# A change to a kernel

A Trainium2 kernel in Tile for eight cores. Each change is traced through the code before it is run; then its result is given, and at the end why.

## The inputs

From the reference program:

~~~python
D_MODEL = 2048
BATCH = 1
SEQ = 512
DEPTH = 2
N_MIXERS = 2
N_SSD_LAYERS = (DEPTH + 1) // 2
N_SB_LAYERS = DEPTH // 2
PLE_DIM = 256
SSD_EXPAND = 2
SSD_D_INNER = SSD_EXPAND * D_MODEL
SSD_HEAD_DIM = 64
SSD_N_HEADS = SSD_D_INNER // SSD_HEAD_DIM
SSD_N_GROUPS = 8
SSD_HEADS_PER_GROUP = SSD_N_HEADS // SSD_N_GROUPS
SSD_D_STATE = 128
SSD_D_CONV = 4
SSD_CHUNK = 128
SSD_CONV_DIM = SSD_D_INNER + 2 * SSD_N_GROUPS * SSD_D_STATE
SSD_IN_DIM = SSD_D_INNER + SSD_CONV_DIM + SSD_N_HEADS
SB_HEAD_DIM = 128
SB_N_HEADS = D_MODEL // SB_HEAD_DIM
SB_WIDTH = SB_N_HEADS * SB_HEAD_DIM
SB_QBLOCK = 128
NORM_EPS = 1e-6
GATED_NORM_EPS = 1e-5
kernel_name = "ssd_stickbreaking_interleaved_ple"
_drawn_inputs = setup_float32
def setup_float32(seed: int = 0) -> dict:
    key = jax.random.key(0)
    ks = jax.random.split(key, 24)
    f32 = jnp.float32
    nrm = lambda k, shape, sc: jax.random.normal(k, shape, f32) * sc
    dt0 = jnp.exp(jax.random.uniform(ks[7], (N_SSD_LAYERS, SSD_N_HEADS), f32)
                  * (math.log(0.1) - math.log(0.001)) + math.log(0.001))
    return {
        "x": nrm(ks[0], (BATCH, SEQ, D_MODEL), 1.0),
        "p": nrm(ks[1], (DEPTH, BATCH, SEQ, PLE_DIM), 1.0),
        "norm_w": 1.0 + nrm(ks[2], (DEPTH, D_MODEL), 0.02),
        "ssd_in_w": nrm(ks[3], (N_SSD_LAYERS, D_MODEL, SSD_IN_DIM), D_MODEL ** -0.5),
        "ssd_conv_w": nrm(ks[4], (N_SSD_LAYERS, SSD_D_CONV, SSD_CONV_DIM), SSD_D_CONV ** -0.5),
        "ssd_conv_b": nrm(ks[5], (N_SSD_LAYERS, SSD_CONV_DIM), 0.02),
        "ssd_dt_bias": dt0 + jnp.log(-jnp.expm1(-dt0)),
        "ssd_a_log": jnp.log(jax.random.uniform(ks[8], (N_SSD_LAYERS, SSD_N_HEADS), f32, 1.0, 16.0)),
        "ssd_d": 1.0 + nrm(ks[9], (N_SSD_LAYERS, SSD_N_HEADS), 0.02),
        "ssd_gnorm_w": 1.0 + nrm(ks[10], (N_SSD_LAYERS, SSD_D_INNER), 0.02),
        "ssd_out_w": nrm(ks[11], (N_SSD_LAYERS, SSD_D_INNER, D_MODEL), SSD_D_INNER ** -0.5),
        "sb_in_w": nrm(ks[12], (N_SB_LAYERS, D_MODEL, 4 * SB_WIDTH), D_MODEL ** -0.5),
        "sb_qn_w": 1.0 + nrm(ks[13], (N_SB_LAYERS, SB_HEAD_DIM), 0.02),
        "sb_kn_w": 1.0 + nrm(ks[14], (N_SB_LAYERS, SB_HEAD_DIM), 0.02),
        "sb_out_w": nrm(ks[15], (N_SB_LAYERS, SB_WIDTH, D_MODEL), SB_WIDTH ** -0.5),
        "ple_norm_w": 1.0 + nrm(ks[16], (DEPTH, D_MODEL), 0.02),
        "ple_gate_w": nrm(ks[17], (DEPTH, D_MODEL, D_MODEL), D_MODEL ** -0.5),
        "ple_proj_w": nrm(ks[18], (DEPTH, PLE_DIM, D_MODEL), 0.5 * PLE_DIM ** -0.5),
    }
def setup_float32(seed=0):
    import zlib
    import numpy as np
    out = dict(_drawn_inputs(seed))
    spreads = {}
    factors = {'ssd_conv_b': 2.789,
     'ssd_d': 5.352,
     'ssd_gnorm_w': 4.082,
     'sb_qn_w': 8.0,
     'sb_kn_w': 8.0,
     'ple_norm_w': 8.0}
    for name, (base, spread) in spreads.items():
        noise = np.random.default_rng([zlib.crc32(name.encode()), seed]).standard_normal(out[name].shape)
        drawn = base * np.exp(spread * noise) if base else spread * noise
        out[name] = __import__('jax').numpy.asarray(drawn.astype(out[name].dtype))
    for name, factor in factors.items():
        out[name] = (out[name] * factor).astype(out[name].dtype)
    return out
def setup_inputs():
    return {k: jnp.asarray(v).astype(jnp.bfloat16) for k, v in setup_float32(0).items()}
~~~

## The kernel

This version passes the check below.

~~~python
from concourse import bass, mybir
from concourse.masks import make_identity
BF = mybir.dt.bfloat16
F32 = mybir.dt.float32
ACT = mybir.ActivationFunctionType
ALU = mybir.AluOpType
GROUPS = [list(range(8))]
NCH = 4
L = 128
D = 2048
KT = 16
EPS = 1e-6
GEPS = 1e-5
ORDER = ""
SPIN = 40
class Queue:
    def __init__(self, steps, engine, name, depend, marks, group=1):
        self.steps, self.engine, self.name, self.group = steps, engine, name, group
        self.depend, self.marks = depend, marks
    def __getattr__(self, fn):
        def call(*args, mark=None, after=None, **kw):
            def go():
                done = getattr(self.engine, fn)(*args, **kw)
                if mark:
                    self.marks[mark] = done
                if after:
                    self.depend(done, self.marks[after])
            self.add(go)
        return call
    def add(self, f):
        last = self.steps[-1] if self.steps else None
        if last is None or last[0] != self.name or len(last[1]) >= self.group:
            last = (self.name, [])
            self.steps.append(last)
        last[1].append(f)
def input_shard_spec():
    ax = ("core_a", "core_b", "hbm")
    return {
        "x": (None, None, ax),
        "norm_w": (None, ax),
        "p": ("core_a", None, ("core_b", "hbm"), None),
        "ssd_dt_bias": (None, ax),
        "ssd_a_log": (None, ax),
        "ssd_d": (None, ax),
        "ssd_gnorm_w": (None, ax),
        "ssd_out_w": (None, None, ax),
        "sb_out_w": (None, None, ax),
        "ple_norm_w": (None, ax),
        "ple_gate_w": (None, None, ax),
        "ple_proj_w": (None, None, ax),
    }
def bc_in(ap, n):
    p, m = ap.shape
    return ap.unsqueeze(2).to_broadcast([p, m, n])
def bc_mid(ap, n):
    p, m = ap.shape
    return ap.unsqueeze(1).to_broadcast([p, n, m])
def kernel(tc, ins, outs):
    nc = tc.nc
    ins = {k: v[tuple(slice(None) for _ in v.shape)] for k, v in ins.items()}
    V, S, P, T, SP = nc.vector, nc.scalar, nc.gpsimd, nc.tensor, nc.sync
    pid_sp = nc.sync.partition_id()
    pid_ac = nc.scalar.partition_id()
    x = ins["x"][0]
    in_w = ins["ssd_in_w"][0]
    sb_w = ins["sb_in_w"][0]
    out = outs[0][0]
    P0_cm = tc.tile_pool(name="keep", bufs=1)
    P0 = P0_cm.__enter__()
    work_cm = tc.tile_pool(name="work", bufs=2)
    work = work_cm.__enter__()
    ps_mm_cm = tc.tile_pool(name="psmm", bufs=4, space=bass.MemoryType.PSUM)
    ps_mm = ps_mm_cm.__enter__()
    ps_tp_cm = tc.tile_pool(name="pstp", bufs=2, space=bass.MemoryType.PSUM)
    ps_tp = ps_tp_cm.__enter__()
    ps_sm_cm = tc.tile_pool(name="pssm", bufs=2, space=bass.MemoryType.PSUM)
    ps_sm = ps_sm_cm.__enter__()
    def mm(shape):
        return ps_mm.tile(shape, F32, name="mm", tag="mm")
    def tpp(shape):
        return ps_tp.tile(shape, BF, name="tp", tag="tp")
    def smp(shape):
        return ps_sm.tile(shape, F32, name="sm", tag="sm")
    def f520(nm):
        return work.tile([128, 520], F32, name=nm, tag="f520", bufs=8)
    def b512(nm):
        return work.tile([128, 512], BF, name=nm, tag="b512", bufs=8)
    def f256(nm):
        return work.tile([128, 256], F32, name=nm, tag="f256", bufs=5)
    def b256(nm):
        return work.tile([128, 256], BF, name=nm, tag="b256", bufs=5)
    def heads(ap):
        return ap.rearrange("p (h d) -> p h d", h=8)
    ygat = [P0.tile([128, 8, 4, L], BF, name=f"ygat{c}") for c in range(NCH)]
    agp = [P0.tile([128, 2, 8, 129], F32, name=f"agp{i}") for i in range(2)]
    agat = [agp[c // 2][:, c % 2] for c in range(NCH)]
    bgat = [P0.tile([128, 8, 129], F32, name=f"bgat{c}")[:] for c in range(NCH)]
    ogat = [ygat[c][:, :, 0:2, :] for c in range(NCH)]
    W_out = P0.tile([128, 32, 256], BF, name="W_out")
    W_pr = P0.tile([128, 4, 256], BF, name="W_pr")
    W_g0 = P0.tile([128, KT, 256], BF, name="W_g0")
    W_x = P0.tile([128, KT, 512], BF, name="W_x")
    W_bc = P0.tile([128, 2, KT, 128], BF, name="W_bc")
    W_z = P0.tile([128, KT, 512], BF, name="W_z")
    W_dt = P0.tile([128, 2, 64], BF, name="W_dt")
    W_vg = W_x
    W_qk = [P0.tile([128, 8, 512], BF, name="W_qk0")[:], W_bc[:].rearrange("p a k c -> p (a k c)").rearrange("p (k c) -> p k c", c=512)]
    wz = W_z[:].rearrange("p k c -> p (k c)").rearrange("p (a k c) -> p a k c", a=2, c=256)
    W_so, W_g1 = wz[:, 0], wz[:, 1]
    h = P0.tile([128, NCH, 256], F32, name="h")
    pgat = h[:].bitcast(BF).rearrange("p c (l f) -> p (c l) f", l=2)
    p_sb = P0.tile([128, 256], BF, name="p_sb")
    dgat = P0.tile([128, 8, 36], F32, name="dgat")
    dsum = P0.tile([128, 36], F32, name="dsum")
    sq4 = P0.tile([128, 4], F32, name="sq4")
    rx4 = P0.tile([128, 4], F32, name="rx4")
    xs = P0.tile([128, NCH, 256], BF, name="xs")
    pph = P0.tile([128, 2 * NCH, 256], BF, name="pph")
    ident = P0.tile([128, 128], BF, name="ident")
    one_bf = P0.tile([1, 128], BF, name="one_bf")
    qk_w = P0.tile([128, 1], F32, name="qk_w")
    U_bf = P0.tile([128, 128], BF, name="U_bf")
    SL_bf = P0.tile([128, 128], BF, name="SL_bf")
    mats = P0.tile([128, 3, 128], F32, name="mats")
    nhalf = P0.tile([128, 8], F32, name="nhalf")
    pad = P0.tile([128, 1], F32, name="pad")
    halfc = P0.tile([128, 1], F32, name="halfc")
    cols = P0.tile([128, 64], F32, name="cols")
    rows24 = P0.tile([128, 24], F32, name="rows24")
    diagD = P0.tile([128, 4, 128], BF, name="diagD")
    rb = P0.tile([128, 512], F32, name="rb")
    xpre = P0.tile([128, 6, 259], BF, name="xpre")
    dec = [heads(f520("dec")[:].bitcast(BF)[:, 0:1024]) for c in range(NCH)]
    stf = P0.tile([128, 512], F32, name="stf")
    stage = P0.tile([40, 128], BF, name="stage")
    nstage = P0.tile([4, 128], BF, name="nstage")
    srow = P0.tile([1, 24], BF, name="srow")
    dt = P0.tile([128, NCH * 8], F32, name="dt")
    adt = P0.tile([128, NCH * 8], F32, name="adt")
    ex = P0.tile([128, 3, NCH * 8], F32, name="ex")
    dv = P0.tile([128, 4, NCH * 8], F32, name="dv")
    ea = P0.tile([128, 8], F32, name="ea")
    kT = P0.tile([128, 2, 512], BF, name="kT")
    vv = P0.tile([128, NCH, 256], BF, name="vv")
    order_cm = tc.manual_schedule()
    order_cm.__enter__()
    sbv = sb_w.rearrange("(k p) (j c) -> p k j c", p=128, j=4)
    cw, cb = ins["ssd_conv_w"][0], ins["ssd_conv_b"]
    NW0, NW1, PN, GN, CW, CB, QN = 0, 2, 4, 8, 12, 36, 42
    def row(c0, n):
        return stage[c0 - 4:c0 - 4 + n, :]
    def depend(late, early):
        tc.add_manual_dep(late.ins, early.ins.name, mybir.DependencyInfo(mybir.DependencyClass.Sync, mybir.DependencyReason.DATA), reason="transfers in order of need")
    def load_x(q, k0, k1):
        return SP.dma_start(
            out=W_x[:, k0:k1, q * 256:(q + 1) * 256],
            in_=in_w[k0 * 128:k1 * 128, bass.ds(pid_sp * 512 + 4096 + q * 256, 256)].rearrange("(k p) c -> p k c", p=128),
        )
    SP.dma_start(out=xs[:], in_=x.rearrange("(c p) f -> p c f", p=128))
    S.dma_start(out=nstage[:], in_=ins["norm_w"].rearrange("l (k p) -> (l k) p", p=128))
    P.dma_start(out=srow[:, 0:8], in_=ins["ssd_dt_bias"])
    P.dma_start(out=srow[:, 8:16], in_=ins["ssd_a_log"])
    P.dma_start(out=srow[:, 16:24], in_=ins["ssd_d"])
    SP.dma_start(out=W_dt[:], in_=in_w[bass.ds(pid_sp * 256, 256), 10240:10304].rearrange("(j p) c -> p j c", p=128))
    load_x(0, 0, 8)
    SP.dma_start(out=row(PN, 4), in_=ins["ple_norm_w"].rearrange("l (k p) -> (l k) p", p=128))
    SP.dma_start(out=row(GN, 4), in_=ins["ssd_gnorm_w"][0].rearrange("(k p) -> k p", p=128))
    for t in range(4):
        S.dma_start(out=row(CW + 4 * t, 4), in_=cw[t, bass.ds(pid_ac * 512, 512)].rearrange("(k p) -> k p", p=128))
    S.dma_start(out=row(CW + 16, 4), in_=cw[:, bass.ds(pid_ac * 128 + 4096, 128)])
    S.dma_start(out=row(CW + 20, 4), in_=cw[:, bass.ds(pid_ac * 128 + 5120, 128)])
    SP.dma_start(out=row(QN, 1), in_=ins["sb_qn_w"])
    SP.dma_start(out=row(QN + 1, 1), in_=ins["sb_kn_w"])
    SP.dma_start(out=row(CB, 4), in_=cb[0, bass.ds(pid_sp * 512, 512)].rearrange("(k p) -> k p", p=128))
    SP.dma_start(out=row(CB + 4, 1), in_=cb[:, bass.ds(pid_sp * 128 + 4096, 128)])
    SP.dma_start(out=row(CB + 5, 1), in_=cb[:, bass.ds(pid_sp * 128 + 5120, 128)])
    load_x(0, 8, 16)
    def load_rest(after):
        depend(load_x(1, 0, 8), after)
        load_x(1, 8, 16)
        for i in range(2):
            SP.dma_start(out=W_bc[:, i], in_=in_w[:, bass.ds(pid_sp * 128 + 8192 + 1024 * i, 128)].rearrange("(k p) c -> p k c", p=128))
        for q in range(2):
            SP.dma_start(
                out=W_z[:, q * 8:(q + 1) * 8, :],
                in_=in_w[q * 1024:(q + 1) * 1024, bass.ds(pid_sp * 512, 512)].rearrange("(k p) c -> p k c", p=128),
            )
        for q in range(4):
            SP.dma_start(
                out=W_out[:, q * 8:(q + 1) * 8, :],
                in_=ins["ssd_out_w"][0, q * 1024:(q + 1) * 1024, :].rearrange("(k p) c -> p k c", p=128),
            )
        SP.dma_start(out=W_pr[:], in_=ins["ple_proj_w"].rearrange("l (k p) c -> p (l k) c", p=128))
        SP.dma_start(out=p_sb[:], in_=ins["p"][0, 0])
        for q in range(2):
            SP.dma_start(out=W_g0[:, q * 8:(q + 1) * 8, :], in_=ins["ple_gate_w"][0, q * 1024:(q + 1) * 1024, :].rearrange("(k p) c -> p k c", p=128))
        for j in range(2):
            SP.dma_start(out=W_qk[0][:, :, j * 256:(j + 1) * 256], in_=sbv[:, 0:8, j, bass.ds(pid_sp * 256, 256)])
    def load_vg():
        for j in range(2):
            SP.dma_start(out=W_vg[:, :, j * 256:(j + 1) * 256], in_=sbv[:, :, 2 + j, bass.ds(pid_sp * 256, 256)])
    def load_k():
        for j in range(2):
            SP.dma_start(out=W_qk[1][:, :, j * 256:(j + 1) * 256], in_=sbv[:, 8:16, j, bass.ds(pid_sp * 256, 256)])
    def load_tail():
        for q in range(2):
            SP.dma_start(out=W_so[:, q * 8:(q + 1) * 8, :], in_=ins["sb_out_w"][0, q * 1024:(q + 1) * 1024, :].rearrange("(k p) c -> p k c", p=128), after=f"mix{2 * q + 1}")
        for q in range(2):
            SP.dma_start(out=W_g1[:, q * 8:(q + 1) * 8, :], in_=ins["ple_gate_w"][1, q * 1024:(q + 1) * 1024, :].rearrange("(k p) c -> p k c", p=128), after=f"ple{2 * q + 1}")
    make_identity(nc, ident[:])
    V.memset(nhalf[:], -0.5)
    V.memset(halfc[:], 0.5)
    V.memset(mats[:], 1.0)
    V.memset(one_bf[:], 1.0)
    V.memset(U_bf[:], 0.0)
    P.affine_select(out=mats[:, 0, :], in_=mats[:, 0, :], pattern=[[1, 128]], compare_op=ALU.is_ge, fill=0.0, base=0, channel_multiplier=-1)
    P.affine_select(out=mats[:, 1, :], in_=mats[:, 1, :], pattern=[[-1, 128]], compare_op=ALU.is_gt, fill=0.0, base=0, channel_multiplier=1)
    tps = tpp([128, 4])
    T.transpose(tps[:], nstage[:], ident[0:4, 0:4])
    V.tensor_copy(cols[:, 0:4], tps[:])
    def tapcol(t, j):
        i = CW + (4 * t + j if j < 4 else 16 + 4 * (j - 4) + t)
        return cols[:, i:i + 1]
    cc_cm = tc.collective(
        replica_groups=GROUPS,
        shared_outs=[t[:] for t in (*ygat, *agp, dgat)] + bgat + [pgat],
        sems=7 * NCH + 2,
    )
    cc = cc_cm.__enter__()
    sems = iter(cc.sems)
    def bcast(dst, src, pat, form="repeat"):
        sem = next(sems)
        def go():
            inc = cc.remote_dma_broadcast_einops(dst, src, remote_sem=sem, **{form: pat})
            cc.wait_inc(sem, inc, acquire=[dst])
        if isinstance(P, Queue):
            P.add(go)
        else:
            go()
    def rstd_of(dst, src, n, scale, eps):
        m = work.tile([128, 8], F32, name="rst", tag="rst", bufs=4)
        V.tensor_scalar(m[:, 0:n], src, scale, eps, op0=ALU.mult, op1=ALU.add)
        P.tensor_tensor(out=dst, in0=m[:, 0:n], in1=nhalf[:, 0:n], op=ALU.pow)
    def send_sq(sq):
        pay = work.tile([128, 129], F32, name="pay", tag="pay", bufs=4)
        junk = b256("junk")
        S.activation(junk[:], sq, ACT.Square, accum_out=pay[:, 128:129])
        return pay
    def send_rows(pay, src, wcol, gat, n=129):
        pt = tpp([128, 2, 128])
        for j in range(2):
            T.transpose(pt[:, j, :], src[:, j * 128:(j + 1) * 128], ident[:])
        V.tensor_tensor(pay[:, 0:128].bitcast(BF).rearrange("p (j t) -> p j t", j=2), pt[:], bc_in(cols[:, wcol:wcol + 2], 128), op=ALU.mult)
        bcast(gat[:, :, 0:n], pay[:, 0:n], "R p f -> S p R f")
    def recv_rstd(c, gat, scale, eps, nm):
        ssum = work.tile([128, 1], F32, name="ssum", tag="ssum")
        V.tensor_reduce(ssum[:], gat[c][:, :, 128:129].rearrange("p r o -> p (r o)"), axis=mybir.AxisListType.X, op=ALU.add)
        r = work.tile([128, 1], F32, name=nm, tag=nm, bufs=4)
        rstd_of(r[:], ssum[:], 1, scale, eps)
        return r
    def hview(gat, c, kk):
        return gat[c][:, kk // 2, (kk % 2) * 64:(kk % 2) * 64 + 64].bitcast(BF)
    dps = smp([128, NCH, 64])
    dpay = f520("dpay")[:, 0:288].rearrange("p (d f) -> p d f", d=8)
    for c in range(NCH):
        pay = work.tile([128, 129], F32, name="pay", tag="pay", bufs=4)
        send_rows(pay, xs[:, c, :], NW0, agat[c], 128)
        for j in range(2):
            T.matmul(dps[:, c, :], lhsT=pay[:, j * 64:(j + 1) * 64].bitcast(BF), rhs=W_dt[:, j, :], start=(j == 0), stop=(j == 1))
    for c in range(NCH):
        junk = b256("junk")
        S.activation(junk[:], xs[:, c, :], ACT.Square, accum_out=sq4[:, c:c + 1])
    V.tensor_copy(dpay[:, :, 0:32].rearrange("p d (c h) -> p d c h", c=NCH), dps[:].rearrange("p c (d h) -> p d c h", d=8))
    V.tensor_copy(dpay[:, :, 32:36], bc_mid(sq4[:], 8))
    bcast(dgat[:], dpay, "R p S f -> S p R f", "rearrange")
    load_rest(P.memset(pad[:], 0.0))
    spp = mm([128, 512])
    for i in range(SPIN):
        T.matmul(spp[:, 0:128], lhsT=U_bf[:], rhs=U_bf[:], start=True, stop=True)
    steps = []
    V, S, P, SP = (Queue(steps, e, n, depend, {}) for e, n in ((V, "V"), (S, "S"), (P, "P"), (SP, "D")))
    T = Queue(steps, T, "T", depend, {}, 4)
    SP.marks = V.marks
    def setup_cols():
        V.tensor_copy(U_bf[:], mats[:, 0, :])
        V.tensor_copy(SL_bf[:], mats[:, 1, :])
        V.memset(xpre[:, :, 0:3], 0.0)
        tps = tpp([128, 40])
        T.transpose(tps[:], stage[:], ident[0:40, 0:40])
        V.tensor_copy(cols[:, 4:44], tps[:])
        V.tensor_scalar(qk_w[:], cols[:, QN:QN + 1], cols[:, QN + 1:QN + 2], 128.0 ** -0.5, op0=ALU.mult, op1=ALU.mult)
        rps = smp([128, 24])
        T.matmul(rps[:], lhsT=one_bf[:], rhs=srow[:], start=True, stop=True)
        V.tensor_copy(rows24[:], rps[:])
        for j in range(4):
            P.tensor_tensor(out=diagD[:, j, :].rearrange("p (a d) -> p a d", a=2), in0=ident[:].rearrange("p (a d) -> p a d", a=2), in1=bc_in(rows24[:, 16 + 2 * j:18 + 2 * j], 64), op=ALU.mult)
    rx = [rx4[:, c:c + 1] for c in range(NCH)]
    def norm_rows():
        V.tensor_reduce(dsum[:], dgat[:].rearrange("p r f -> p f r"), axis=mybir.AxisListType.X, op=ALU.add)
        rstd_of(rx4[:], dsum[:, 32:36], 4, 1.0 / D, EPS)
        dg = f520("dg")[:, 0:512].rearrange("p (c t) -> p c t", c=NCH)
        V.tensor_tensor(dg, bc_mid(ident[:], NCH), bc_in(rx4[:], 128), op=ALU.mult)
        ps = smp([128, 512])
        T.matmul(ps[:], lhsT=mats[:, 2, :], rhs=dg, start=True, stop=True)
        S.activation(rb[:], ps[:], ACT.Copy)
    def decays():
        dv0 = dv[:, 0, :].rearrange("p (c h) -> p c h", c=NCH)
        V.tensor_tensor(dv0, dsum[:, 0:32].rearrange("p (c h) -> p c h", c=NCH), bc_in(rx4[:], 8), op=ALU.mult)
        V.tensor_tensor(dv0, dv0, bc_mid(rows24[:, 0:8], NCH), op=ALU.add)
        S.activation(dv[:, 1, :], dv[:, 0, :], ACT.Abs)
        S.activation(dv[:, 2, :], dv[:, 1, :], ACT.Exp, scale=-1.0)
        S.activation(dv[:, 3, :], dv[:, 2, :], ACT.Ln, bias=1.0)
        S.activation(ea[:], rows24[:, 8:16], ACT.Exp)
        V.scalar_tensor_tensor(dt[:], dv[:, 0, :], 0.0, dv[:, 3, :], op0=ALU.max, op1=ALU.add)
        V.scalar_tensor_tensor(adt[:].rearrange("p (c h) -> p c h", c=NCH), dt[:].rearrange("p (c h) -> p c h", c=NCH), -1.0, bc_mid(ea[:], NCH), op0=ALU.mult, op1=ALU.mult)
    def decay_cols():
        exs = smp([128, 3, NCH * 8])
        for i in range(3):
            T.matmul(exs[:, i, :], lhsT=mats[:, i, :], rhs=adt[:], start=True, stop=True)
        S.activation(ex[:], exs[:], ACT.Exp)
    def decay_mat(c):
        rh = f520("rh")[:].bitcast(BF)[:, 0:1024]
        rh3 = heads(rh)
        P.tensor_tensor(out=rh3, in0=bc_mid(U_bf[:], 8), in1=bc_in(adt[:, c * 8:(c + 1) * 8], 128), op=ALU.mult)
        for q in range(2):
            sg = smp([128, 4, 128])
            T.matmul(sg[:], lhsT=SL_bf[:], rhs=rh3[:, q * 4:(q + 1) * 4, :], start=True, stop=True)
            S.activation(dec[c][:, q * 4:(q + 1) * 4, :], sg[:], ACT.Exp)
    xbc = {}
    zs = {}
    accs = {}
    def xproj(hf, j):
        t0 = hf * 256
        if hf not in xbc:
            xbc[hf] = work.tile([128, 6, 256], BF, name="xbc", tag="xbc", bufs=2)
        ps = mm([128, 256])
        for k in range(KT):
            w = W_x[:, k, j * 128:(j + 1) * 128] if j < 4 else W_bc[:, j - 4, k, :]
            T.matmul(ps[:], lhsT=w, rhs=agp[hf][:, :, k // 2, (k % 2) * 64:(k % 2) * 64 + 64].bitcast(BF), start=(k == 0), stop=(k == KT - 1))
        accs[hf, j] = ps
    def conv(hf, j):
        t0 = hf * 256
        ps = accs[hf, j]
        if hf == 1:
            V.tensor_copy(xpre[:, j, 0:3], xpre[:, j, 256:259])
        V.tensor_tensor(xpre[:, j, 3:259], ps[:], rb[:, t0:t0 + 256], op=ALU.mult)
        acc = f256("acc")
        S.activation(acc[:], xpre[:, j, 3:259], ACT.Identity, scale=tapcol(3, j), bias=cols[:, CB + j:CB + j + 1])
        for t in range(3):
            V.scalar_tensor_tensor(acc[:], xpre[:, j, t:t + 256], tapcol(t, j), acc[:], op0=ALU.mult, op1=ALU.add)
        accs[hf, j] = acc
    def silu(hf, j):
        S.activation(xbc[hf][:, j, :], accs[hf, j][:], ACT.Silu)
    def zproj(c):
        ps = mm([128, 512])
        for k in range(KT):
            T.matmul(ps[:], lhsT=hview(agat, c, k), rhs=W_z[:, k, :], start=(k == 0), stop=(k == KT - 1))
        z = b512("z")
        S.activation(z[:], ps[:], ACT.Silu, scale=rx[c])
        zs[c] = z
    def send_p():
        pp_ = tpp([128, 2, 128])
        for j in range(2):
            T.transpose(pp_[:, j, :], p_sb[:, j * 128:(j + 1) * 128], ident[:])
        pT = b256("pT")
        S.activation(pT[:].rearrange("p (j t) -> p j t", j=2), pp_[:], ACT.Copy)
        bcast(pgat, pT[:], "R p f -> S p R f")
    def embed(lc):
        ps = smp([128, 256])
        for j in range(2):
            T.matmul(ps[:], lhsT=pgat[:, lc, j * 128:(j + 1) * 128], rhs=W_pr[:, (lc // NCH) * 2 + j, :], start=(j == 0), stop=(j == 1))
        S.activation(pph[:, lc, :], ps[:], ACT.Copy, scale=0.5)
    stb = {}
    def scan_chunk(c):
        hf, o = c // 2, (c % 2) * 128
        xb = xbc[hf]
        dt_c = dt[:, c * 8:(c + 1) * 8]
        sp = smp([128, 128])
        T.matmul(sp[:], lhsT=xb[:, 4, o:o + 128], rhs=xb[:, 5, o:o + 128], start=True, stop=True)
        pt = tpp([128, 5, 128])
        for j in range(5):
            T.transpose(pt[:, j, :], xb[:, j, o:o + 128], ident[:])
        scm = b256("scm")
        V.tensor_tensor(scm[:, 0:128], sp[:], U_bf[:], op=ALU.mult)
        M = dec[c]
        V.tensor_tensor(M, dec[c], bc_mid(scm[:, 0:128], 8), op=ALU.mult)
        xdt = b512("xdt")
        V.tensor_tensor(heads(xdt[:]), pt[:, 0:4, :].rearrange("p j (a d) -> p (j a) d", a=2), bc_in(dt_c, 64), op=ALU.mult)
        if c < NCH - 1:
            Bt = b256("Bt")
            S.activation(Bt[:, 0:128], pt[:, 4, :], ACT.Copy)
            xde = b512("xde")
            P.tensor_tensor(out=heads(xde[:]), in0=heads(xdt[:]), in1=bc_in(ex[:, 1, c * 8:(c + 1) * 8], 64), op=ALU.mult)
        yd = mm([128, 512])
        for j in range(4):
            T.matmul(yd[:, j * 128:(j + 1) * 128], lhsT=xb[:, j, o:o + 128], rhs=diagD[:, j, :], start=(j == 0), stop=False, skip_group_check=True)
        for hh in range(8):
            T.matmul(yd[:, hh * 64:(hh + 1) * 64], lhsT=M[:, hh, :], rhs=xdt[:, hh * 64:(hh + 1) * 64], start=False, stop=(hh == 7), skip_group_check=True)
        y = b512("y")
        if c > 0:
            yo = mm([128, 512])
            T.matmul(yo[:], lhsT=xb[:, 5, o:o + 128], rhs=stb[c][:], start=True, stop=True)
            t1 = f520("t1")[:, 0:512]
            V.tensor_tensor(heads(t1), heads(yo[:]), bc_in(ex[:, 0, c * 8:(c + 1) * 8], 64), op=ALU.mult)
            V.tensor_tensor(t1, t1, yd[:], op=ALU.add)
            V.tensor_tensor(y[:], t1, zs[c][:], op=ALU.mult)
        else:
            V.tensor_tensor(y[:], yd[:], zs[c][:], op=ALU.mult)
        yn = b512("yn")
        gss = work.tile([128, 1], F32, name="gss", tag="gss")
        S.activation(yn[:], y[:], ACT.Square, accum_out=gss[:])
        if c < NCH - 1:
            if c > 0:
                P.tensor_tensor(out=heads(stf[:]), in0=heads(stf[:]), in1=bc_in(ex[:, 2, c * 8:(c + 1) * 8], 64), op=ALU.mult)
            cs = mm([128, 512])
            T.matmul(cs[:], lhsT=Bt[:, 0:128], rhs=xde[:], start=True, stop=True)
            nb = b512("stb")
            if c == 0:
                S.activation(nb[:], cs[:], ACT.Copy)
                V.tensor_copy(stf[:], cs[:])
            else:
                V.tensor_tensor(stf[:], stf[:], cs[:], op=ALU.add)
                S.activation(nb[:], stf[:], ACT.Copy)
            stb[c + 1] = nb
        rg = work.tile([128, 1], F32, name="rg", tag="rg")
        rstd_of(rg[:], gss[:], 1, 1.0 / 512, GEPS)
        V.tensor_scalar(yn[:], y[:], rg[:], None, op0=ALU.mult)
        pt2 = tpp([128, 4, 128])
        for j in range(4):
            T.transpose(pt2[:, j, :], yn[:, j * 128:(j + 1) * 128], ident[:])
        yp = b512("yp")[:].rearrange("p (j t) -> p j t", j=4)
        V.tensor_tensor(yp, pt2[:], bc_in(cols[:, GN:GN + 4], 128), op=ALU.mult)
        bcast(ygat[c][:], yp, "R p b t -> S p R b t")
    def send_h(c, wcol, gat):
        hb = b256("hb")
        V.tensor_copy(hb[:], h[:, c, :])
        pay = send_sq(h[:, c, :])
        send_rows(pay, hb[:], wcol, gat[c])
    def out_proj0(c):
        ps = mm([128, 256])
        for kk in range(32):
            T.matmul(ps[:], lhsT=ygat[c][:, kk // 4, kk % 4, :], rhs=W_out[:, kk, :], start=(kk == 0), stop=(kk == 31))
        V.tensor_tensor(h[:, c, :], ps[:], xs[:, c, :], op=ALU.add, mark=f"mix{c}")
        send_h(c, PN, agat)
    def gate(c, W_g):
        rh = recv_rstd(c, agat, 4.0 / D, 4.0 * EPS, "rgate")
        ps = mm([128, 256])
        for kk in range(KT):
            T.matmul(ps[:], lhsT=hview(agat, c, kk), rhs=W_g[:, kk, :], start=(kk == 0), stop=(kk == KT - 1))
        th = f256("th")
        S.activation(th[:], ps[:], ACT.Tanh, scale=rh[:])
        return th
    def gate0(c):
        th = gate(c, W_g0)
        V.scalar_tensor_tensor(th[:], th[:], 1.0, pph[:, c, :], op0=ALU.add, op1=ALU.mult)
        V.tensor_tensor(h[:, c, :], h[:, c, :], th[:], op=ALU.add, mark=f"ple{c}")
        send_h(c, NW1, bgat)
    qTs, gsl = {}, {}
    def in_proj1(c):
        r = recv_rstd(c, bgat, 1.0 / D, EPS, "rsb")
        qk = mm([128, 512])
        for kk in range(KT):
            T.matmul(qk[:], lhsT=hview(bgat, c, kk), rhs=W_qk[kk // 8][:, kk % 8, :], start=(kk == 0), stop=(kk == KT - 1))
        ss4 = work.tile([128, 4], F32, name="ss4", tag="ss4")
        junk = b512("junk5")
        for i in range(4):
            S.activation(junk[:, i * 128:(i + 1) * 128], qk[:, i * 128:(i + 1) * 128], ACT.Square, scale=r[:], accum_out=ss4[:, i:i + 1])
        vg = mm([128, 512])
        for kk in range(KT):
            T.matmul(vg[:], lhsT=hview(bgat, c, kk), rhs=W_vg[:, kk, :], start=(kk == 0), stop=(kk == KT - 1))
        r4 = work.tile([128, 4], F32, name="r4", tag="r4")
        rstd_of(r4[:], ss4[:], 4, 1.0 / 128, EPS)
        V.tensor_scalar(r4[:], r4[:], r[:], None, op0=ALU.mult)
        qkn = b512("qkn")
        V.tensor_tensor(qkn[:].rearrange("p (i d) -> p i d", i=4), qk[:].rearrange("p (i d) -> p i d", i=4), bc_in(r4[:], 128), op=ALU.mult)
        S.activation(vv[:, c, :], vg[:, 0:256], ACT.Copy, scale=r[:])
        gs = f256("gs")
        S.activation(gs[:], vg[:, 256:512], ACT.Silu, scale=r[:])
        gsl[c] = gs
        pt = tpp([128, 4, 128])
        for i in range(4):
            T.transpose(pt[:, i, :], qkn[:, i * 128:(i + 1) * 128], ident[:])
        qT = b256("qT")
        V.tensor_scalar(qT[:].rearrange("p (i t) -> p i t", i=2), pt[:, 0:2, :], qk_w[:], None, op0=ALU.mult)
        V.tensor_copy(kT[:, :, c * L:(c + 1) * L], pt[:, 2:4, :])
        qTs[c] = qT
    def attend(c):
        Wd = (c + 1) * L
        ths, atts, aTs = [], [], []
        for hd in range(2):
            sc = mm([128, 512])
            T.matmul(sc[:, 0:Wd], lhsT=qTs[c][:, hd * 128:(hd + 1) * 128], rhs=kT[:, hd, 0:Wd], start=True, stop=True)
            th = f520("ath")
            S.activation(th[:, 0:Wd], sc[:, 0:Wd], ACT.Tanh, scale=0.5)
            P.affine_select(out=th[:, Wd - 128:Wd], in_=th[:, Wd - 128:Wd], pattern=[[-1, 128]], compare_op=ALU.is_gt, fill=-1.0, base=0, channel_multiplier=1)
            ths.append(th)
        for hd in range(2):
            th = ths[hd]
            om = f520("om")
            V.tensor_scalar(om[:, 0:Wd], th[:, 0:Wd], -1.0, 1.0, op0=ALU.mult, op1=ALU.add)
            V.tensor_tensor_scan(om[:, 0:Wd][:, ::-1], om[:, 0:Wd][:, ::-1], halfc[:].to_broadcast([128, Wd]), 1.0, op0=ALU.mult, op1=ALU.mult)
            att = b512("att")
            V.scalar_tensor_tensor(att[:, 0:Wd - 1], th[:, 0:Wd - 1], 1.0, om[:, 1:Wd], op0=ALU.add, op1=ALU.mult)
            V.tensor_scalar(att[:, Wd - 1:Wd], th[:, Wd - 1:Wd], 1.0, None, op0=ALU.add)
            atts.append(att)
        for hd in range(2):
            pt = tpp([128, 4, 128])
            for b in range(c + 1):
                T.transpose(pt[:, b, :], atts[hd][:, b * 128:(b + 1) * 128], ident[:])
            aT = b512("aT")[:].rearrange("p (b t) -> p b t", b=4)
            S.activation(aT[:, 0:c + 1, :], pt[:, 0:c + 1, :], ACT.Copy, scale=0.5)
            aTs.append(aT)
        po = smp([128, 256])
        for hd in range(2):
            for b in range(c + 1):
                T.matmul(po[:, hd * 128:(hd + 1) * 128], lhsT=aTs[hd][:, b, :], rhs=vv[:, b, hd * 128:(hd + 1) * 128], start=(b == 0), stop=(b == c))
        og = b256("og")
        V.tensor_tensor(og[:], po[:], gsl[c][:], op=ALU.mult)
        pt = tpp([128, 2, 128])
        for j in range(2):
            T.transpose(pt[:, j, :], og[:, j * 128:(j + 1) * 128], ident[:])
        op_ = b256("opay")[:].rearrange("p (j t) -> p j t", j=2)
        V.tensor_copy(op_, pt[:])
        bcast(ogat[c], op_, "R p b t -> S p R b t")
    def out_proj1(c):
        ps = mm([128, 256])
        for kk in range(KT):
            T.matmul(ps[:], lhsT=ogat[c][:, kk // 2, kk % 2, :], rhs=W_so[:, kk, :], start=(kk == 0), stop=(kk == KT - 1))
        V.tensor_tensor(h[:, c, :], h[:, c, :], ps[:], op=ALU.add)
        send_h(c, PN + 2, agat)
    def gate1(c):
        th = gate(c, W_g1)
        V.scalar_tensor_tensor(th[:], th[:], 1.0, pph[:, NCH + c, :], op0=ALU.add, op1=ALU.mult)
        fp = work.tile([128, 129], F32, name="fp", tag="pay", bufs=4)[:, 0:128]
        V.tensor_tensor(fp.bitcast(BF), h[:, c, :], th[:], op=ALU.add)
        dst = bgat[c][:, :, 0:128]
        bcast(dst, fp, "R p f -> S p R f")
        SP.dma_start(out=out[c * L:(c + 1) * L, :].rearrange("p (r f) -> p r f", r=8), in_=dst.bitcast(BF))
    norm_rows()
    setup_cols()
    decays()
    decay_cols()
    for c in range(NCH):
        decay_mat(c)
    for hf in range(2):
        for j in range(6):
            xproj(hf, j)
            conv(hf, j)
            silu(hf, j)
        if hf:
            load_vg()
            load_k()
        for c in (2 * hf, 2 * hf + 1):
            zproj(c)
        for c in (2 * hf, 2 * hf + 1):
            scan_chunk(c)
    send_p()
    for lc in range(2 * NCH):
        embed(lc)
    for stage in (out_proj0, gate0, in_proj1, attend):
        for c in range(NCH):
            stage(c)
    load_tail()
    for stage in (out_proj1, gate1):
        for c in range(NCH):
            stage(c)
    for i in [int(n) for n in ORDER.split()] or range(len(steps)):
        for f in steps[i][1]:
            f()
    order_cm.__exit__(None, None, None)
    cc_cm.__exit__(None, None, None)
    for cm in (ps_sm_cm, ps_tp_cm, ps_mm_cm, work_cm, P0_cm):
        cm.__exit__(None, None, None)
~~~

## The check

Each version is built for the chip and then run in the instruction-level simulator with its race detector on. The run must end, and the outputs must be finite and agree with the reference within bounds. A version can fail by a data race, a semaphore race, a deadlock, NaN or inf, wrong values, a read of memory that it has not written, or a refusal by the build. The simulator fills memory that was never written with NaN and refuses most reads of bytes that still belong to an earlier tile. Tile gives a tile its slot at its first write; tiles of one tag take their slots in the order in which the code first writes them, while other ready work may be reordered; a deadlock over slots is found when the kernel is built.

## Change 1, to the kernel above

~~~diff
--- before.py
+++ after.py
@@ -12,7 +12,7 @@
 EPS = 1e-6
 GEPS = 1e-5
 ORDER = ""
-SPIN = 40
+SPIN = (18, 24)
 class Queue:
     def __init__(self, steps, engine, name, depend, marks, group=1):
         self.steps, self.engine, self.name, self.group = steps, engine, name, group
@@ -158,23 +158,22 @@
         )
     SP.dma_start(out=xs[:], in_=x.rearrange("(c p) f -> p c f", p=128))
     S.dma_start(out=nstage[:], in_=ins["norm_w"].rearrange("l (k p) -> (l k) p", p=128))
-    P.dma_start(out=srow[:, 0:8], in_=ins["ssd_dt_bias"])
-    P.dma_start(out=srow[:, 8:16], in_=ins["ssd_a_log"])
-    P.dma_start(out=srow[:, 16:24], in_=ins["ssd_d"])
     SP.dma_start(out=W_dt[:], in_=in_w[bass.ds(pid_sp * 256, 256), 10240:10304].rearrange("(j p) c -> p j c", p=128))
     load_x(0, 0, 8)
-    SP.dma_start(out=row(PN, 4), in_=ins["ple_norm_w"].rearrange("l (k p) -> (l k) p", p=128))
-    SP.dma_start(out=row(GN, 4), in_=ins["ssd_gnorm_w"][0].rearrange("(k p) -> k p", p=128))
-    for t in range(4):
-        S.dma_start(out=row(CW + 4 * t, 4), in_=cw[t, bass.ds(pid_ac * 512, 512)].rearrange("(k p) -> k p", p=128))
+    S.dma_start(out=row(CW, 16).rearrange("(t k) p -> t k p", k=4), in_=cw[:, bass.ds(pid_ac * 512, 512)].rearrange("t (k p) -> t k p", p=128))
     S.dma_start(out=row(CW + 16, 4), in_=cw[:, bass.ds(pid_ac * 128 + 4096, 128)])
     S.dma_start(out=row(CW + 20, 4), in_=cw[:, bass.ds(pid_ac * 128 + 5120, 128)])
-    SP.dma_start(out=row(QN, 1), in_=ins["sb_qn_w"])
-    SP.dma_start(out=row(QN + 1, 1), in_=ins["sb_kn_w"])
     SP.dma_start(out=row(CB, 4), in_=cb[0, bass.ds(pid_sp * 512, 512)].rearrange("(k p) -> k p", p=128))
     SP.dma_start(out=row(CB + 4, 1), in_=cb[:, bass.ds(pid_sp * 128 + 4096, 128)])
     SP.dma_start(out=row(CB + 5, 1), in_=cb[:, bass.ds(pid_sp * 128 + 5120, 128)])
-    load_x(0, 8, 16)
+    def load_small():
+        SP.dma_start(out=srow[:, 0:8], in_=ins["ssd_dt_bias"])
+        SP.dma_start(out=srow[:, 8:16], in_=ins["ssd_a_log"])
+        SP.dma_start(out=srow[:, 16:24], in_=ins["ssd_d"])
+        SP.dma_start(out=row(PN, 4), in_=ins["ple_norm_w"].rearrange("l (k p) -> (l k) p", p=128))
+        SP.dma_start(out=row(GN, 4), in_=ins["ssd_gnorm_w"][0].rearrange("(k p) -> k p", p=128))
+        SP.dma_start(out=row(QN, 1), in_=ins["sb_qn_w"])
+        SP.dma_start(out=row(QN + 1, 1), in_=ins["sb_kn_w"])
     def load_rest(after):
         depend(load_x(1, 0, 8), after)
         load_x(1, 8, 16)
@@ -207,20 +206,23 @@
             SP.dma_start(out=W_so[:, q * 8:(q + 1) * 8, :], in_=ins["sb_out_w"][0, q * 1024:(q + 1) * 1024, :].rearrange("(k p) c -> p k c", p=128), after=f"mix{2 * q + 1}")
         for q in range(2):
             SP.dma_start(out=W_g1[:, q * 8:(q + 1) * 8, :], in_=ins["ple_gate_w"][1, q * 1024:(q + 1) * 1024, :].rearrange("(k p) c -> p k c", p=128), after=f"ple{2 * q + 1}")
+    def tapcol(t, j):
+        i = CW + (4 * t + j if j < 4 else 16 + 4 * (j - 4) + t)
+        return cols[:, i:i + 1]
+    V.memset(U_bf[:], 0.0)
     make_identity(nc, ident[:])
+    V.memset(mats[:], 1.0)
     V.memset(nhalf[:], -0.5)
     V.memset(halfc[:], 0.5)
-    V.memset(mats[:], 1.0)
     V.memset(one_bf[:], 1.0)
-    V.memset(U_bf[:], 0.0)
-    P.affine_select(out=mats[:, 0, :], in_=mats[:, 0, :], pattern=[[1, 128]], compare_op=ALU.is_ge, fill=0.0, base=0, channel_multiplier=-1)
-    P.affine_select(out=mats[:, 1, :], in_=mats[:, 1, :], pattern=[[-1, 128]], compare_op=ALU.is_gt, fill=0.0, base=0, channel_multiplier=1)
+    spp = mm([128, 512])
+    def spin(n):
+        for i in range(n):
+            T.matmul(spp[:, 0:128], lhsT=U_bf[:], rhs=U_bf[:], start=True, stop=True)
+    spin(SPIN[0])
     tps = tpp([128, 4])
     T.transpose(tps[:], nstage[:], ident[0:4, 0:4])
     V.tensor_copy(cols[:, 0:4], tps[:])
-    def tapcol(t, j):
-        i = CW + (4 * t + j if j < 4 else 16 + 4 * (j - 4) + t)
-        return cols[:, i:i + 1]
     cc_cm = tc.collective(
         replica_groups=GROUPS,
         shared_outs=[t[:] for t in (*ygat, *agp, dgat)] + bgat + [pgat],
@@ -262,21 +264,33 @@
         return gat[c][:, kk // 2, (kk % 2) * 64:(kk % 2) * 64 + 64].bitcast(BF)
     dps = smp([128, NCH, 64])
     dpay = f520("dpay")[:, 0:288].rearrange("p (d f) -> p d f", d=8)
-    for c in range(NCH):
-        pay = work.tile([128, 129], F32, name="pay", tag="pay", bufs=4)
-        send_rows(pay, xs[:, c, :], NW0, agat[c], 128)
-        for j in range(2):
-            T.matmul(dps[:, c, :], lhsT=pay[:, j * 64:(j + 1) * 64].bitcast(BF), rhs=W_dt[:, j, :], start=(j == 0), stop=(j == 1))
+    pays = [work.tile([128, 129], F32, name="pay", tag="pay", bufs=4) for c in range(NCH)]
     for c in range(NCH):
         junk = b256("junk")
         S.activation(junk[:], xs[:, c, :], ACT.Square, accum_out=sq4[:, c:c + 1])
+    for i in range(2):
+        pt = tpp([128, 4, 128])
+        for j in range(4):
+            T.transpose(pt[:, j, :], xs[:, 2 * i + j // 2, (j % 2) * 128:(j % 2) * 128 + 128], ident[:])
+        for c in (2 * i, 2 * i + 1):
+            made = V.tensor_tensor(pays[c][:, 0:128].bitcast(BF).rearrange("p (j t) -> p j t", j=2), pt[:, 2 * (c % 2):2 * (c % 2) + 2, :], bc_in(cols[:, NW0:NW0 + 2], 128), op=ALU.mult)
+            if i == 0:
+                bcast(agat[c][:, :, 0:128], pays[c][:, 0:128], "R p f -> S p R f")
+        if i == 0:
+            depend(load_x(0, 8, 16), made)
+            load_small()
+    for c in range(NCH):
+        for j in range(2):
+            T.matmul(dps[:, c, :], lhsT=pays[c][:, j * 64:(j + 1) * 64].bitcast(BF), rhs=W_dt[:, j, :], start=(j == 0), stop=(j == 1))
+    V.tensor_copy(dpay[:, :, 32:36], bc_mid(sq4[:], 8))
     V.tensor_copy(dpay[:, :, 0:32].rearrange("p d (c h) -> p d c h", c=NCH), dps[:].rearrange("p c (d h) -> p d c h", d=8))
-    V.tensor_copy(dpay[:, :, 32:36], bc_mid(sq4[:], 8))
     bcast(dgat[:], dpay, "R p S f -> S p R f", "rearrange")
+    for c in (2, 3):
+        bcast(agat[c][:, :, 0:128], pays[c][:, 0:128], "R p f -> S p R f")
     load_rest(P.memset(pad[:], 0.0))
-    spp = mm([128, 512])
-    for i in range(SPIN):
-        T.matmul(spp[:, 0:128], lhsT=U_bf[:], rhs=U_bf[:], start=True, stop=True)
+    P.affine_select(out=mats[:, 0, :], in_=mats[:, 0, :], pattern=[[1, 128]], compare_op=ALU.is_ge, fill=0.0, base=0, channel_multiplier=-1)
+    P.affine_select(out=mats[:, 1, :], in_=mats[:, 1, :], pattern=[[-1, 128]], compare_op=ALU.is_gt, fill=0.0, base=0, channel_multiplier=1)
+    spin(SPIN[1])
     steps = []
     V, S, P, SP = (Queue(steps, e, n, depend, {}) for e, n in ((V, "V"), (S, "S"), (P, "P"), (SP, "D")))
     T = Queue(steps, T, "T", depend, {}, 4)
~~~

### Trace

1. Hunks in order.
   - (a) `SPIN` becomes `(18, 24)`.
   - (b) The three `srow` loads leave queue P. The `PN`, `GN` and `QN` rows of `stage` move into `load_small` on SP. The four tap loads become one DMA into `row(CW, 16)` viewed as `t k p`. `load_x(0, 8, 16)` moves later.
   - (c) `tapcol` moves up and the memsets are reordered. Both `affine_select` calls leave this place. `spp` (tag `mm`) is taken early and `spin(18)` runs before the first transpose.
   - (d) The four `pay` tiles are made in a list. The squares move ahead. There are two `[128, 4, 128]` transposes per pair of chunks (tag `tp`). The sends are reordered to agat 0, agat 1, dgat, agat 2, agat 3. `depend(load_x(0, 8, 16), made)` is new.
   - (e) The `affine_select` calls and `spin(24)` come after `load_rest`.

2. `SPIN`: are there leftover uses as an integer? The loop `for i in range(SPIN)` is removed, and `spin(SPIN[0])` and `spin(SPIN[1])` take integers. `U_bf` is zeroed by `V.memset(U_bf[:], 0.0)` before the first spin, so the operand is written. Each matmul has start and stop set, writes 128 fp32 columns of one bank, and nobody reads `spp`. The queued `V.tensor_copy(U_bf[:], mats[:, 0, :])` comes after spin(24) in program order, and Tile tracks that write after read.

3. Slots of tag `mm`: `spp` is still the first one written, and the next is the `xproj(0, 0)` tile. There are four slots, and `spp` is released after the 42nd spin. T runs that spin before any queued step, so no wait runs backward.

4. `stage` coverage, rows as `c0 - 4`: PN 0..3, GN 4..7, CW 8..23, then 24..27 and 28..31, CB 32..35, 36 and 37, QN 38 and 39. That is all 40 rows. `load_small` looks up the name `stage` when called, and the call sits in the `i == 0` branch, long before `for stage in (out_proj0, ...)` rebinds that name. `srow` is filled at 0:8, 8:16 and 16:24 before the queued `rhs=srow[:]`.

5. The merged tap DMA. The source `cw[:, ds(pid*512, 512)]` is [4, 512], viewed as [4, 4, 128]. The destination `stage[8:24]` viewed as `(t k) p -> t k p` is also [4, 4, 128]. Pairs by hand: (t=0, k=0) goes to row 8, (1, 2) to row 14, (3, 3) to row 23. `tapcol(t, j)` reads column 12 + 4t + j, which is stage row 8 + 4t + j. So the indices agree.

6. Is that destination a legal pattern? Its dims are [4 rows, 4], [1 row, 4], [1, 128], so a non-leading dim steps whole partitions. The Trainium skill's DMA page warns that such an SBUF-side pattern builds and runs but takes the partition from dim 0 only, with later steps staying inside the partition. Read literally, row 9 would be missed and its bytes would land after `stage` in partition 8.
   Against that, 4 rows is exactly 4 times 1 row. The two leading dims are therefore one uniform step over 16 consecutive partitions, unlike the page's `(k p) f -> p k f`, whose order is transposed. Any folding of contiguous dims gives [1 row, 16], [1, 128], which obeys the rule. Whether the builder folds them is not on the printed lines. This stays open as the main risk: unwritten rows reaching `T.transpose(tps[:], stage[:], ...)` if nothing folds.

7. The moved `load_x(0, 8, 16)`: does SP waiting on `made` close a cycle? `made` is V's product for c = 1. It needs `pt` from T, which needs `xs` (SP's first DMA) and `ident`. It also needs `cols[:, 0:4]`, from `nstage` on the S queue. SP issued `xs`, `W_dt`, `load_x(0, 0, 8)` and the CB rows before the wait. Nothing V or T does up to `made` needs a later SP transfer. No cycle.

8. The transposes. For i = 0, j = 0..3 read xs chunk 0 columns 0 and 128, then chunk 1 columns 0 and 128, because `2 * i + j // 2` gives 0, 0, 1, 1. For i = 1 it gives 2, 2, 3, 3. V reads `pt[:, 0:2]` for even c and `pt[:, 2:4]` for odd c. A `pt` is 4 x 128 x 2 = 1024 bytes, within one bank, and bf16 runs of 128 start on a 4-byte boundary, as the PSUM page requires for transposes. Tag `tp` has two slots for `tps`, pt0 and pt1; pt1 needs `tps` released, which V's copy into `cols` does earlier.

9. `pays`: four tiles of tag `pay` on four slots, first written for c = 0, 1, 2, 3. Column 128 is never written here, but only `[:, 0:128]` is sent and only the bf16 halves are read by the matmuls. `agat` column 128 is unwritten until `send_h`, and `recv_rstd` reads it only after that. The next `pay` tile comes in `out_proj0`, behind the sends of chunks 2 and 3.

10. `dps`: for each c, j = 0 starts and j = 1 adds, back to back. The next c's start clears bits over the bank but not data, and the previous group is finished by then. Operands are `pays[c]` from V and `W_dt` from SP, both issued earlier. The result is 4 x 64 x 4 = 1024 bytes, one bank.

11. `dpay` and `sq4`: the squares write `sq4[:, c]` for all c before `bc_mid(sq4[:], 8)` is read. Columns 32:36 and 0:32 are both written before the dgat send. Swapping the two copies changes nothing.

12. Semaphores: the total stays at agat 4, dgat 1, ygat 4, `out_proj0` 4, `gate0` 4, pgat 1, ogat 4, `out_proj1` 4, `gate1` 4, which is 30 = 7 * 4 + 2. Each send takes its own from `next(sems)`, in the same order on all cores. Each send precedes its own wait. Dgat's wait now stands before sends 2 and 3, yet dgat's payload needs only local `pays`, `W_dt` and `sq4`, so no core waits on a peer's later send.

13. Reuse of `agat` by remote writers: `out_proj0(c)` on a peer needs `ygat[c]` from every core. This core sends it after `zproj(c)` and the `xproj` reads of `agp`. The new order of sends does not touch that chain.

14. `mats`: `memset` writes all three planes. The masks are now cut on P after `memset(pad)`. Their first readers are queued: `setup_cols` for planes 0 and 1, `decay_cols` for all, while `norm_rows` uses only plane 2. All readers follow in program order, and the operands are SBUF on GpSimd. This closes.

15. Weighing. Everything except the tap DMA closes on printed lines. The riskiest new access is `row(CW, 16).rearrange("(t k) p -> t k p", k=4)`. Its addresses are a uniform walk over 16 partitions and match `tapcol` index for index, which favours a pass. If its inner partition step is instead taken inside a row, 12 of the tap rows stay unwritten, and the transpose of `stage` would meet that first. The forecast is a pass, with real doubt on that one line.

Verdict before the run: it passes the check (chance of passing: 64 in 100).

### Result

The version read memory that it had not written, or went out of bounds.

~~~text
concourse.bass_interp.WorkerFailure: Worker process crashed during simulation: 1 (exit code 1), 2 (exit code 1), 3 (exit code 1), 4 (exit code 1), 5 (exit code 1), 6 (exit code 1), 7 (exit code 1), 8 (exit code 1)
Worker 1 raised ValueError: stage_158: access pattern [[512, 4], [1, 512]] at element offset 1024, with 2-byte elements, spans bytes [0, 1024) of each partition, counted from the tensor's first byte there, but the tensor's bytes there are [0, 256). On trn2 a run past the end does not wrap into the next partition: it lands on whatever is allocated after the tensor in the same one. Keep the access inside the tensor, or allocate one tensor that covers the whole range
(The other workers' errors are in this exception's `raised`, and on stderr.)
~~~

## Trying a fix

Step 6 found it. In the message, offset 1024 is `stage` row 8, `[512, 4]` steps four rows, and `[1, 512]` folds k into p: 1024 bytes against a 256-byte row. The destination needs rows on dim 0; one load per tap gives that.

~~~diff
--- before.py
+++ after.py
@@ -161,5 +161,6 @@
     SP.dma_start(out=W_dt[:], in_=in_w[bass.ds(pid_sp * 256, 256), 10240:10304].rearrange("(j p) c -> p j c", p=128))
     load_x(0, 0, 8)
-    S.dma_start(out=row(CW, 16).rearrange("(t k) p -> t k p", k=4), in_=cw[:, bass.ds(pid_ac * 512, 512)].rearrange("t (k p) -> t k p", p=128))
+    for t in range(4):
+        S.dma_start(out=row(CW + 4 * t, 4), in_=cw[t, bass.ds(pid_ac * 512, 512)].rearrange("(k p) -> k p", p=128))
     S.dma_start(out=row(CW + 16, 4), in_=cw[:, bass.ds(pid_ac * 128 + 4096, 128)])
     S.dma_start(out=row(CW + 20, 4), in_=cw[:, bass.ds(pid_ac * 128 + 5120, 128)])
~~~

Each tap load now writes four whole rows, 8 + 4t to 11 + 4t, so rows 8 to 23 are filled and `tapcol` keeps its indices. The three added loads on S wait for no data and cost no tile space. What remains is the untested rest of the change: the late `load_x(0, 8, 16)`, the reordered sends and the early `spp`, any of which the first message could have hidden. Their dependencies close, so a pass is likely. Chance of passing: 89 in 100.

The patched version passed the check.

The patched version passed in the simulator; it was not run on a chip. The patch cures the fault: every tap transfer now keeps its four partitions on dim 0. It gives up the merging of the four tap loads into one. The run accepts the moved loads, the reordered sends and the split spin together, but tests none of them alone. No other printed transfer splits the partitions of its SBUF tile.

## Why change 1 failed

The Trainium skill's DMA page gives the rule: an SBUF-side pattern takes its partition from dim 0 only, and a run past the row stays in that partition. Before the change, each `row(CW + 4 * t, 4)` kept its partitions on dim 0.

A chip would be harmed, by that page's measurements (this kernel was not run there): taps for k = 1..3 land in 768 bytes after `stage` in partitions 8, 12, 16 and 20.

The trace in hindsight. Step 6 found the line and the page's rule, and its literal reading was the right one, but it argued against that reading and left the point open: "Any folding of contiguous dims gives [1 row, 16], [1, 128], which obeys the rule." It assumed a fold of the two leading dims, where it is the trailing pair that folds. As written, the view has a non-leading dim stepping one whole row; folded as in the message, it runs past the end of the row. The page names both as faults; its `(k p) f -> p k f` is an example, so a different order was no exemption.

Step 5's index pairing holds only in the flat view, and step 4's "all 40 rows" is wrong: of rows 8 to 23, this transfer reaches 8, 12, 16 and 20 alone. Step 15 rightly counted twelve unwritten rows, but it repeated step 6's "uniform walk over 16 partitions", which is false, and put the transpose first; the transfer itself is refused earlier. Step 1(d) miscounts: the code takes one `[128, 4, 128]` tile per pair of chunks, two in all, as step 8 reads it.

The thirty semaphores in step 12 recount correctly, but "Dgat's wait now stands before sends 2 and 3" treats a declaration as a wait: `cc.wait_inc` by default executes nothing and holds no engine, and this core's later accesses to `dgat` wait for the count. The patched version keeps that order of sends and passed.

To carry over. When several row transfers are merged into one DMA by splitting the partition dim of an SBUF tile, check that only dim 0 of the resulting view steps partitions and that the later dims stay within one row's bytes; agreement of the flat indices does not show where the bytes land.
